# A change to a kernel

A Trainium2 kernel in raw Bass. Each change is traced through the code before it is run; then its result is given, and at the end why.

## The inputs

From the reference program:

~~~python
D_MODEL = 1024
BATCH = 1
SEQ = 512
DEPTH = 2
DEC_BATCH = 8
DEC_SEQ = 16
PAST_LEN = 256
CHUNK = 64
N_EVEN = (DEPTH + 1) // 2
N_ODD = DEPTH // 2
RMS_EPS = 1e-6
LN_EPS = 1e-5
CONF_DIM = 512
CONF_WIDTH = 31
SSD_HEADS = 8
SSD_HEAD_DIM = 64
SSD_DIM = SSD_HEADS * SSD_HEAD_DIM
SSD_STATE = 128
SSD_GROUPS = 2
SSD_CONV = 4
SSD_XBC = SSD_DIM + 2 * SSD_GROUPS * SSD_STATE
SSD_CHUNK = CHUNK
EV_PROJ = 2 * CONF_DIM + SSD_DIM + SSD_XBC + SSD_HEADS
EV_MIX = CONF_DIM + SSD_DIM
SC_DIM = 512
SC_WIDTH = 3
FOX_HEADS = 8
FOX_HEAD_DIM = 64
FOX_DIM = FOX_HEADS * FOX_HEAD_DIM
Q_BLOCK = 128
OD_PROJ = 3 * SC_DIM + 3 * FOX_DIM + FOX_HEADS
OD_MIX = SC_DIM + FOX_DIM
MEM_TOKENS = 256
MEM_HEADS = 4
MEM_HEAD_DIM = 128
MEM_DIM = MEM_HEADS * MEM_HEAD_DIM
FFN_DIM = -(-8 * D_MODEL // (3 * 256)) * 256
kernel_name = 'hybrid_stream_encoder_step'
~~~

The reference program's inputs, by name, type and shape:

~~~text
x_prompt: float32 [1, 512, 1024]
x_sample: float32 [8, 16, 1024]
state_conf_conv: float32 [1, 8, 30, 512]
state_ssd_conv: float32 [1, 8, 3, 1024]
state_ssd: float32 [1, 8, 8, 64, 128]
state_sconv: float32 [1, 8, 2, 512]
cache_fox_k: float32 [1, 8, 256, 8, 64]
cache_fox_v: float32 [1, 8, 256, 8, 64]
cache_fox_logf: float32 [1, 8, 256, 8]
cache_mem_k: float32 [2, 8, 256, 4, 128]
cache_mem_v: float32 [2, 8, 256, 4, 128]
mem_prompt: float32 [1, 256, 1024]
norm_mix_g: float32 [2, 1024]
norm_cross_g: float32 [2, 1024]
norm_mem_g: float32 [2, 1024]
norm_ffn_g: float32 [2, 1024]
ev_w_in: float32 [1, 1024, 2568]
ev_w_out: float32 [1, 1024, 1024]
conf_dw_w: float32 [1, 31, 512]
conf_dw_b: float32 [1, 512]
conf_ln_g: float32 [1, 512]
conf_ln_b: float32 [1, 512]
ssd_conv_w: float32 [1, 4, 1024]
ssd_conv_b: float32 [1, 1024]
ssd_dt_bias: float32 [1, 8]
ssd_a_log: float32 [1, 8]
ssd_d: float32 [1, 8]
ssd_norm_g: float32 [1, 512]
od_w_in: float32 [1, 1024, 3080]
od_w_out: float32 [1, 1024, 1024]
sconv_w: float32 [1, 3, 512]
fox_q_norm_g: float32 [1, 64]
fox_k_norm_g: float32 [1, 64]
fox_f_bias: float32 [1, 8]
xa_wq: float32 [2, 1024, 512]
xa_wk: float32 [2, 1024, 512]
xa_wv: float32 [2, 1024, 512]
xa_wo: float32 [2, 512, 1024]
xa_q_norm_g: float32 [2, 128]
xa_k_norm_g: float32 [2, 128]
ffn_w1: float32 [2, 1024, 2816]
ffn_w3: float32 [2, 1024, 2816]
ffn_w2: float32 [2, 2816, 1024]
~~~

## The kernel

This version passes the check below. Parts that the changes do not touch are left out, as marked.

~~~python
from contextlib import ExitStack
import numpy as np
import concourse.bass as bass
from concourse import mybir
F32 = mybir.dt.float32
F32R = mybir.dt.float32r
ALU = mybir.AluOpType
ACT = mybir.ActivationFunctionType
AX_X = mybir.AxisListType.X
P = 128
D = 1024
KD = D // P
SEQ, REQ, STEP = 512, 8, 16
NS = REQ * STEP
T = SEQ + NS
PAST = 256
HID = 2816
KH = HID // P
HALF = KH // 2
KS = 6
CONF, CW = 512, 31
XBC, XW = 1024, 4
SC, SW = 512, 3
NH = 8
HD = 64
MH, MT = 4, 256
CPROMPT, CREQ = CW - 1 + SEQ, CW - 1 + STEP
CONF_ROW = CPROMPT + REQ * CREQ
XPROMPT, XREQ = XW - 1 + SEQ, XW - 1 + STEP
XBC_ROW = XPROMPT + REQ * XREQ
SPROMPT, SREQ = SW - 1 + SEQ, SW - 1 + STEP
SC_ROW = SPROMPT + REQ * SREQ
NCH = T // P
NSEG = SEQ // P + REQ
KALL = PAST + STEP
NEG = -1e30
RING = 4
WCH = 2048
LAYERS = 2
CONST = {}
def _place(table, name, n):
    table[name] = (table.get("_", 0), n)
    table["_"] = table.get("_", 0) + n
# ... lines 44 to 46 left out
PAR = {}
# ... lines 48 to 53 left out
SCAN_TILES = 5 * (NCH - 1) + 4 + REQ
TILE = {}
# ... lines 56 to 62 left out
TILE0 = {k: v[0] for k, v in TILE.items() if k != "_"}
APPLIED, NORM, _a, _m = {}, [], 0, 0
# ... lines 65 to 70 left out
    APPLIED[_n] = _a
    NORM.append((_c == 0, _m if _c == 0 else _a))
def summed(m):
    return m + 1 + (4 if m >= 24 else 0)
CHUNKS, CHUNK, PIECE0 = [], {}, {"_": 0}
def _chunks(name, count, width, ends):
    CHUNK[name] = len(CHUNKS)
    CHUNKS.extend(("w_" + name, i, width, ends(i)) for i in range(count))
def _pairs(tile):
    return lambda i: TILE0[tile] + 2 * i + 2
def _cross_ffn(l):
    _chunks("q" + l, 2, WCH, _pairs("q" + l))
    _chunks("wo" + l, 4, 4 * 256, _pairs("wo" + l))
    for half in "ab":
        for name in ("up" + l + half, "down" + l + half):
            PIECE0[name] = PIECE0["_"]
            count, width = (HALF, WCH) if name[0] == "u" else (KD, HALF * P)
            PIECE0["_"] += 2 * count
            _chunks(name, count, width, lambda i: -(PIECE0[name] + 2 * i + 2))
# ... lines 90 to 103 left out
FOX_ITEMS = [(h, qt) for h in range(NH) for qt in range(4)]
NFOX = 4 * NH + REQ
NX = 10
SCALE_X = 128 ** -0.5
def build(nc, dram):
    ctx = ExitStack()
    with ctx:
        def sb(name, shape):
            return ctx.enter_context(nc.sbuf_tensor(name, shape, F32))
        def sem(name):
            return ctx.enter_context(nc.semaphore(name))
        const = sb("const", [P, CONST["_"]])
        par = sb("par", [P, PAR["_"]])
        def cst(name, rows=P):
            o, n = CONST[name]
            return const[0:rows, o:o + n]
        def pr(name, i=0, rows=P):
            o = PAR[name][0] + i
            return par[0:rows, o:o + 1]
# ... lines 123 to 135 left out
        ARENA = 24064
        with nc.sbuf_tensor("h", [P, KD, T], F32) as h:
            with nc.sbuf_tensor("arena", [P, ARENA], F32) as arena:
                pass
        hs = ctx.enter_context(nc.sbuf_tensor("h_split", [P, 2, KD, T], F32R))
        gs = ctx.enter_context(nc.sbuf_tensor("g_split", [P, 2, HALF, T], F32R))
        ws = ctx.enter_context(nc.sbuf_tensor("w_split", [P, 2, 2, KD * P], F32R))
        assert 2 * KD * T + 2 * HALF * T + 4 * KD * P <= KD * T + ARENA
        class Region:
            def __init__(self, at=0):
                self.at = at
            def __call__(self, *shape, rows=P):
                n = int(np.prod(shape))
                v = arena[0:rows, self.at:self.at + n]
                self.at += n
                assert self.at <= ARENA, self.at
                names = "abcd"[:len(shape)]
                if len(shape) > 1:
                    v = v.rearrange(f"p ({' '.join(names)}) -> p {' '.join(names)}",
                                    **{c: s for c, s in zip(names[1:], shape[1:])})
                return v
# ... lines 157 to 182 left out
        cgu = r(4, SC_ROW)
# ... lines 184 to 205 left out
        G = [ctx.enter_context(nc.psum_tensor(f"G{i}", [P, 1024], F32)) for i in range(2)]
        S = ctx.enter_context(nc.psum_tensor("S", [P, 2, 512], F32))
        Q = ctx.enter_context(nc.psum_tensor("Q", [P, 2, 512], F32))
        QF = Q[:, :, :].rearrange("p a b -> p (a b)")
        HT = T // 2
        GF = [G[i][:, 512 - HT:512 + HT] for i in range(2)]
# ... lines 212 to 216 left out
        tile_done = sem("tile_done")
# ... lines 218 to 224 left out
        applied = sem("applied")
# ... lines 226 to 238 left out
        CONV_OUTS = 8 + 16
        SCAN_OUTS = CONV_OUTS + 2 + 2
        ODD_OUTS = SCAN_OUTS + 8 + 3
        def tile_wait(eng, n):
            eng.wait_ge(tile_done, n + 1)
        def read_wait(eng, n):
            eng.wait_ge(read[n % 2], n // 2 + 1)
        def padded(buf, j, pad, prompt, req, off):
            a = buf[:, j, off:off + SEQ]
            b = buf[:, j, prompt:prompt + REQ * req].rearrange("p (r t) -> p r t", r=REQ)
            return a, b[:, :, off:off + STEP]
        def raw_tile(k):
            return (tmp, sq)[k // 2 % 2][:, k % 2, :]
        def piece(name, u, s):
            up = name[0] == "u"
            w = ring[:, (CHUNK[name] + u) % RING, 0:WCH if up else HALF * P]\
                .rearrange("p (k n) -> p k n", k=KD if up else HALF)
            src = w[:, :, s * P:(s + 1) * P] if up else w[:, s * KS:HALF if s else KS]
            KT = src.shape[1]
            parts = [ws[:, s, part, 0:KT * P].rearrange("p (k n) -> p k n", k=KT) for part in range(2)]
            return src, parts[0], parts[1]
        def runs(ap):
            return ap.rearrange("p (r t) -> p r t", r=REQ)
# ... lines 262 to 266 left out
            def load(c, idx, free):
                array, _, width, _ = CHUNKS[c]
                if free is not None:
                    done, count = free
                    sp.wait_ge(done, count)
                sp.dma_start(ring[:, c % RING, 0:width], dram[array][idx].rearrange("a p n -> (a p) n"))\
                    .then_inc(chunk_in[c % RING], 16)
            def slot_free(c):
                if c < RING:
                    return None
                count = CHUNKS[c - RING][3]
                return (tile_done, count) if count > 0 else (split, -count)
# ... lines 279 to 297 left out
        def _(pool):
            stores = [0]
            def store(dst, src):
                pool.dma_start(dst, src).then_inc(outs, 16)
                stores[0] += 1
            def stores_landed():
                pool.wait_ge(outs, 16 * stores[0])
# ... lines 305 to 312 left out
            for j in range(4):
                read_wait(pool, TILE0["glu"] + 2 * j + 1)
                store(dram["o_conf_p"][:, j], aglu[:, j, SEQ:SEQ + CW - 1])
                store(dram["o_conf_s"][:, j], aglu[:, j, CPROMPT:].rearrange(
# ... lines 317 to 339 left out
            store(dram["o_ssd_p"], hT)
            read_wait(pool, last)
            read_wait(pool, last - 1)
            store(dram["o_ssd_s"], h0T)
            stores_landed()
            assert stores[0] == SCAN_OUTS
            def cross_caches(l, after):
                tile_wait(pool, after)
                for n in range(4):
                    pool.dma_start(xkc[:, n], dram["mem_k"][l, n]).then_inc(xcache_in[n], 16)
                    pool.dma_start(xvc[:, n], dram["mem_v"][l, n]).then_inc(xcache_in[n], 16)
            cross_caches(0, TILE0["evout"])
            tile_wait(pool, TILE0["cgu"])
            for j in range(4):
                pool.dma_start(cgu[:, j, SPROMPT:].rearrange("p (r t) -> p r t", r=REQ)[:, :, 0:SW - 1],
                               dram["sc_state"][:, j]).then_inc(sc_in, 16)
            pool.dma_start(flog[:, :, 0:PAST], dram["fox_logf"]).then_inc(flog_in, 16)
            def fox_caches(rq):
                if rq >= 2:
                    pool.wait_ge(S_done, 2 * NCH + NX + 4 * NH + rq - 1)
                pool.dma_start(kc[:, rq % 2], dram["fox_k"][rq]).then_inc(keys_in[rq % 2], 16)
                if rq >= 2:
                    tile_wait(pool, TILE0["fo"] + 4 * NH + rq - 2)
                pool.dma_start(vc[:, rq % 2], dram["fox_v"][rq]).then_inc(values_in[rq % 2], 16)
            fox_caches(0)
            fox_caches(1)
            pool.wait_ge(sc_in, 16 * 4)
            for j in range(4):
                read_wait(pool, TILE0["cgu"] + 2 * j + 1)
                store(dram["o_sc_p"][:, j], cgu[:, j, SEQ:SEQ + SW - 1])
                store(dram["o_sc_s"][:, j], cgu[:, j, SPROMPT:].rearrange(
                    "p (r t) -> p r t", r=REQ)[:, :, STEP:])
            pool.wait_ge(applied, APPLIED["fqk.7"])
            store(dram["o_fk"], fqk[:, 4:8, :])
            for c in range(NCH):
                read_wait(pool, TILE0["fv"] + c)
            store(dram["o_fv"], fv)
            pool.wait_ge(f_ready, 1)
            store(dram["o_fl"], fl)
            for rq in range(2, REQ):
                fox_caches(rq)
            stores_landed()
            assert stores[0] == ODD_OUTS
            cross_caches(1, TILE0["odout"] + 7)
            for j in range(KD):
                read_wait(pool, TILE0["down1b"] + j)
                store(dram["o_y"][:, j], x[:, j, :])
            stores_landed()
        @block.tensor
        def _(pe):
            nsq, nready, nstat = [0], [0], [0]
            nS, nQ = [0, 0], [0, 0]
            def mm(out, lhsT, rhs, start, stop, **kw):
                return nc.tensor.matmul(out, lhsT, rhs, start=start, stop=stop, **kw)
            def chunk(c):
                pe.wait_ge(chunk_in[c % RING], 16 * (c // RING + 1))
                return c % RING
            def begin(n, before=None):
                pe.wait_ge(read[n % 2], n // 2 if before is None else before)
                return G[n % 2]
            def project(n, wslot, col, KT, rhs, before=None, start=0, cols=256, stop=True, width=T):
                out = begin(n, before) if start == 0 else G[n % 2]
                wide = min(512, width)
                for k in range(KT):
                    w = ring[:, wslot, k * cols + col:k * cols + col + P]
                    first, last = k == 0 and start == 0, k == KT - 1 and stop
                    m = mm(out[:, 0:wide], w, rhs(start + k)[:, 0:wide], first, last)
                    if width > 512:
                        m = mm(out[:, 512:width], w, rhs(start + k)[:, 512:width], first, last)
                if stop:
                    m.then_inc(tile_done, 1)
            def split_product(n, slot, p, KT, rhs, before=None, normed=None, start=0, stop=True):
                if start == 0:
                    begin(n, before)
                out = GF[n % 2]
                pe.wait_ge(split, p + 1)
                for k in range(KT):
                    if normed is not None:
                        pe.wait_ge(applied, normed + k)
                    for wpart, xpart in ((0, 0), (0, 1), (1, 0)):
                        w = ws[:, slot, wpart, k * P:(k + 1) * P]
                        for f in range(2):
                            fr = slice(f * HT, (f + 1) * HT)
                            m = mm(out[:, fr], w, rhs[:, xpart, start + k, fr],
                                   k == 0 and start == 0 and wpart + xpart == 0,
                                   stop and k == KT - 1 and wpart == 1)
                m.then_inc(tile_done if stop else half_used, 1)
            def rows(buf):
                return lambda k: buf[:, k, :]
            def stat(k, tiles, ones, width=T, src=None):
                if k == 0:
                    pe.wait_ge(stat_read, nstat[0])
                    for b in range(2):
                        pe.wait_ge(Q_read[b], nQ[b])
                    nstat[0] += 1
                if src is None:
                    pe.wait_ge(sq_ready, nready[0] + 1)
                    src = sq[:, nready[0] % 2, :]
                    nready[0] += 1
                wide = min(512, width)
                m = mm(QF[:, 0:wide], ones, src[:, 0:wide], k == 0, k == tiles - 1)
                if width > 512:
                    m = mm(QF[:, 512:width], ones, src[:, 512:width], k == 0, k == tiles - 1)
                m.then_inc(sq_used, 1)
            def fill_S(b):
                pe.wait_ge(S_read[b], nS[b])
                nS[b] += 1
            def fill_Q(b):
                pe.wait_ge(Q_read[b], nQ[b])
                nQ[b] += 1
            pe.wait_ge(const_in, 32)
            ones, ident = cst("ones"), cst("ident")
            def projections(name, tiles, KT, rhs, cols=256, after=None):
                for n in range(tiles):
                    if n % 2 == 0:
                        s = chunk(CHUNK[name] + n // 2)
                    project(TILE0[name] + n, s, n % 2 * P, KT, rhs, cols=cols)
                    if after:
                        after(n)
            def lagged_stat(n):
                if n:
                    stat(n - 1, KD, ones)
            def narrow(name, wname):
                out = begin(TILE0[name])
                o = PAR[wname][0]
                for k in range(KD):
                    w = par[:, o + k * NH:o + (k + 1) * NH]
                    mm(out[0:NH, 0:512], w, h[:, k, 0:512], k == 0, k == KD - 1)
                    m = mm(out[0:NH, 512:T], w, h[:, k, 512:T], k == 0, k == KD - 1)
                m.then_inc(tile_done, 1)
            def frame_major(n, lhs, sa, sc):
                out = begin(n)
                for k in range(KD):
                    mm(out[:, 0:256], lhs(k), ring[:, sa, k * 256:(k + 1) * 256], k == 0, k == KD - 1,
                       skip_group_check=True)
                    m = mm(out[:, 256:512], lhs(k), ring[:, sc, k * 256:(k + 1) * 256], False, k == KD - 1,
                           skip_group_check=True)
                m.then_inc(tile_done, 1)
            for k in range(KD):
                stat(k, KD, ones)
            pe.wait_ge(applied, APPLIED["mix0"])
            projections("glu", 8, KD, rows(h),
                        after=lambda n: n == 1 and [stat(k, KD, ones, MT) for k in range(KD)])
            for l in range(LAYERS):
                for n in range(4):
                    if n % 2 == 0:
                        s = chunk(CHUNK[f"mk{l}"] + n // 2)
                    project(TILE0[f"mk{l}"] + n, s, n % 2 * P, KD, lambda k, l=l: memh[:, l, k, :], width=MT)
                    if n:
                        stat(0, 1, ones, MT)
                stat(0, 1, ones, MT)
                sa, sc = chunk(CHUNK[f"mv{l}"]), chunk(CHUNK[f"mv{l}"] + 1)
                for m2 in range(2):
                    frame_major(TILE0[f"mv{l}"] + m2, lambda k: memh[:, l, k, m2 * P:(m2 + 1) * P], sa, sc)
# ... lines 494 to 502 left out
            for v in range(2):
                for c in range(NCH):
                    at = (v * NCH + c) * NH
                    m = nc.tensor.transpose(out[:, at:at + NH], dtb[:, 1 + v, c * P:(c + 1) * P],
                                            ident[0:NH, 0:NH])
            m.then_inc(tile_done, 1)
            out = begin(n + 1)
            mm(out[:, 0:NSEG * NH], ones[0:NH, :], cdiag[:, :, :].rearrange("p a b -> p (a b)"), True, True)\
                .then_inc(tile_done, 1)
            for k in range(4):
                stat(k, 4, ones)
# ... lines 514 to 516 left out
            for c in range(NCH):
# ... lines 518 to 520 left out
                for j in range(4):
                    m = nc.tensor.transpose(out[:, j * P:(j + 1) * P], xbcc[:, j, fr], ident)
                m.then_inc(tile_done, 1)
                out = begin(n + 1)
                for j in range(2):
                    m = nc.tensor.transpose(out[:, j * P:(j + 1) * P], xbcc[:, 4 + j, fr], ident)
                m.then_inc(tile_done, 1)
                if c == 0:
                    pe.wait_ge(stat_read, nstat[0])
# ... lines 530 to 552 left out
                for hh in range(NH):
                    e = hh % 2
                    m = mm(out[64 * e:64 * e + 64, hh // 2 * P:(hh // 2 + 1) * P],
                           xdt[:, hh * HD:(hh + 1) * HD], Pm[:, hh, :], True, True, skip_group_check=True)
                m.then_inc(tile_done, 1)
                out = begin(n + 3)
                if run:
# ... lines 560 to 565 left out
                else:
# ... lines 567 to 570 left out
                    for j in range(4):
                        m = mm(out[:, j * P:(j + 1) * P], hT[:, j * P:(j + 1) * P], xbcc[:, 6 + j // 2, fr],
                               True, True)
                m.then_inc(tile_done, 1)
                pe.wait_ge(xdte_ready, c + 1)
                read_wait(pe, n + 1)
                for k in range(REQ if run else 1):
                    out = begin(n + 4 + k)
                    for gr in range(2):
                        b = bmask[:, k, gr * P:(gr + 1) * P] if run else btok[:, gr * P:(gr + 1) * P]
                        m = mm(out[:, gr * 256:(gr + 1) * 256], b, xdte[:, gr * 256:(gr + 1) * 256], True, True)
                    m.then_inc(tile_done, 1)
                n += 5
            for gr in range(2):
                for k in range(2):
                    stat(k, 2, ones)
            def cross_and_ffn(l):
                stat(KD - 1, KD, ones)
                pe.wait_ge(applied, APPLIED[f"cross{l}"])
                projections(f"q{l}", 4, KD, rows(h), after=lambda n: n and stat(0, 1, ones))
                stat(0, 1, ones)
                pe.wait_ge(applied, APPLIED[f"q{l}.3"])
                pe.wait_ge(stat_read, nstat[0])
                def scores(it):
                    b = it % 2
                    fill_S(b)
                    if it >= 8:
                        pe.wait_ge(qblk_ready, 1 if l == 0 else 2 + REQ)
                    for sl in range(2):
                        o = S[:, b, sl * MT:(sl + 1) * MT]
                        if it < 8:
                            qt, hh = it // 2, 2 * (it % 2) + sl
# ... lines 603 to 611 left out
                def transposes(it):
                    b = it % 2
                    fill_Q(b)
                    pe.wait_ge(prob_ready, (NX + NFOX) * l + it + 1)
                    for k in range(4):
                        m = nc.tensor.transpose(Q[:, b, k * P:(k + 1) * P],
                                                xP[:, b, k // 2, k % 2 * P:(k % 2 + 1) * P], ident)
                    m.then_inc(Q_done, 1)
                def values(it):
# ... lines 621 to 623 left out
                    for sl in range(2):
# ... lines 625 to 631 left out
                        for e in range(2):
                            for hh in range(MH):
                                at = e * 64 + hh * STEP
                                for kh in range(2):
                                    m = mm(out[:, sl * P + at:sl * P + at + STEP],
                                           xvc[:, pair, e, kh, hh * P:(hh + 1) * P],
                                           xPT[:, b, 2 * sl + kh, at:at + STEP], kh == 0, kh == 1)
                    m.then_inc(tile_done, 1)
                for it in range(NX + 2):
                    if it < NX:
# ... lines 642 to 648 left out
                projections(f"wo{l}", 8, 4, rows(xo), after=lagged_stat)
                stat(KD - 1, KD, ones)
                for half in "ab":
                    t0, p0 = TILE0[f"up{l}{half}"], PIECE0[f"up{l}{half}"]
                    first = APPLIED[f"ffn{l}"] - KD + 1 if half == "a" else None
                    for j in range(2):
                        split_product(t0 + j, j, p0 + j, KD, hs, normed=first if j == 0 else None)
                    with pe.Fori(1, HALF) as i:
                        for j in range(2):
                            split_product(t0 + j, j, i * 2 + (p0 + j), KD, hs, before=i + (t0 + j) // 2)
                    t0, p0 = TILE0[f"down{l}{half}"], PIECE0[f"down{l}{half}"]
                    read_wait(pe, t0 - 1)
                    with pe.Fori(0, KD // 2) as i:
                        for j in range(2):
                            n, p = t0 + j, i * 4 + (p0 + 2 * j)
                            split_product(n, 0, p, KS, gs, before=i + n // 2, stop=False)
                            split_product(n, 1, p + 1, HALF - KS, gs, start=KS)
            pe.wait_ge(mixed, 4)
            pe.wait_ge(applied, APPLIED["gn1"])
            projections("evout", 8, KD, rows(h), after=lagged_stat)
            cross_and_ffn(0)
            for k in range(KD):
                stat(k, KD, ones)
            pe.wait_ge(applied, APPLIED["mix1"])
            projections("cgu", 8, KD, rows(h))
            narrow("f", "wf")
            projections("gb", 4, KD, rows(h))
            projections("fqk", 8, KD, rows(h), after=lambda n: n and stat(0, 1, cst("half")))
            stat(0, 1, cst("half"))
            sa, sc = chunk(CHUNK["fv"]), chunk(CHUNK["fv"] + 1)
            for c in range(NCH):
                frame_major(TILE0["fv"] + c, lambda k: h[:, k, c * P:(c + 1) * P], sa, sc)
            pe.wait_ge(applied, APPLIED["fqk.7"])
            read_wait(pe, TILE0["fv"] + NCH - 2)
            read_wait(pe, TILE0["fv"] + NCH - 1)
            pe.wait_ge(fcum_ready, 1)
            pe.wait_ge(stat_read, nstat[0])
# ... lines 686 to 719 left out
            def fox_tiles(it):
                return FOX_ITEMS[it][1] + 1 if it < 4 * NH else 3
            def fox_transposes(it):
                b = it % 2
                fill_Q(b)
                pe.wait_ge(prob_ready, NX + it + 1)
                for k in range(fox_tiles(it)):
                    m = nc.tensor.transpose(Q[:, b, k * P:(k + 1) * P], fP[:, b, k * P:(k + 1) * P], ident)
                m.then_inc(Q_done, 1)
            def fox_values(it):
                b = it % 2
                out = begin(TILE0["fo"] + it)
                pe.wait_ge(Q_read[b], nQ[b])
                kt = fox_tiles(it)
                if it < 4 * NH:
                    hh = FOX_ITEMS[it][0]
                    e = hh % 2
                    for k in range(kt):
                        m = mm(out[64 * e:64 * e + 64, 0:P], fv[:, k, hh * HD:(hh + 1) * HD], fPT[:, b, k, :],
                               k == 0, k == kt - 1)
                else:
                    rq = it - 4 * NH
                    pe.wait_ge(values_in[rq % 2], 16 * (rq // 2 + 1))
                    for j in range(4):
                        for k in range(kt):
                            v = vc[:, rq % 2, k, j * P:(j + 1) * P] if k < 2 else fv[:, 4, j * P:(j + 1) * P]
                            m = mm(out[:, j * 32:(j + 1) * 32], v, fPT[:, b, k, j * 32:(j + 1) * 32],
                                   k == 0, k == kt - 1)
                m.then_inc(tile_done, 1)
            for it in range(NFOX + 2):
                if it < NFOX:
# ... lines 751 to 760 left out
        def _(act):
            nsq, nsum, nstat, nself = [0], [0], [0], [0]
            def A(*a, **k):
                return nc.scalar.activation(*a, **k)
            def own(ins):
                ins.then_inc(act_self, 1)
                nself[0] += 1
                act.wait_ge(act_self, nself[0])
            def square(src, width=T):
                if nsq[0] >= 2:
                    act.wait_ge(sq_used, summed(nsq[0] - 2))
                A(sq[:, nsq[0] % 2, 0:width], src, ACT.Square).then_inc(sq_ready, 1)
                nsq[0] += 1
            def sums(tiles):
                nsum[0] += tiles
                act.wait_ge(sq_used, nsum[0])
                m = nstat[0]
                if m >= 2:
                    by_pool, count = NORM[m - 2]
                    act.wait_ge(mk_applied if by_pool else applied, count)
                nstat[0] += 1
                return rstd[:, m % 2, :]
            def inv_std(tiles, scale, eps=0, width=T):
                r = sums(tiles)[:, 0:width]
                A(r, QF[:, 0:width], ACT.Ln, scale=scale, bias=small[:, eps:eps + 1]).then_inc(stat_read, 1)
                act.wait_ge(stat_read, nstat[0])
                A(r, r, ACT.Exp, scale=-0.5).then_inc(rstd_ready, 1)
            def evacuate(dst, n, func=ACT.Copy, width=T):
                tile_wait(act, n)
                A(dst, G[n % 2][:, 0:width], func).then_inc(read[n % 2], 1)
            def head_norms(dst, n0, tiles, scale, width=T):
                for j in range(tiles):
                    evacuate(dst(j), n0 + j, width=width)
                    read_wait(act, n0 + j)
                    square(dst(j), width)
                    if j:
                        inv_std(1, scale, width=width)
                inv_std(1, scale, width=width)
            def high_part(name, u, s, done, count, i=0):
                c = CHUNK[name] + u
                if s == 0:
                    act.wait_ge(chunk_in[c % RING], i * 16 + 16 * (c // RING + 1))
                act.wait_ge(done, count)
                src, hi, _ = piece(name, u, s)
                A(hi, src, ACT.Copy).then_inc(high, 1)
            def residual_squares(name, after=None):
                for j in range(KD):
                    read_wait(act, TILE0[name] + j)
                    square(x[:, j, :])
                    if after:
                        after(j)
                inv_std(KD, 1.0 / D)
# ... lines 813 to 818 left out
            for j in range(4):
                if j >= 2:
                    read_wait(act, t0 + 2 * (j - 2) + 1)
                evacuate(tmp[:, j % 2, :], t0 + 2 * j, ACT.Sigmoid)
                if j == 0:
# ... lines 824 to 844 left out
            A(dtb[:, 2, :], dtb[:, 2, :], ACT.Ln, bias=small[0:NH, 2:3]).then_inc(dt_log, 1)
            act.wait_ge(applied, APPLIED["mem"])
            for j in range(4):
                evacuate(zs[:, j, :], TILE0["z"] + j, ACT.Silu)
# ... lines 849 to 856 left out
            A(decay[:, :, :].rearrange("p a b -> p (a b)"), G[n % 2][:, 0:NSEG * NH], ACT.Exp)\
                .then_inc(read[n % 2], 1)
            act.wait_ge(applied, APPLIED["mean"])
            for k in range(4):
                square(acc[:, k, :])
            inv_std(4, 1.0 / CONF, eps=1)
            act.wait_ge(applied, APPLIED["var"])
            for k in range(4):
                A(h[:, k, :], acc[:, k, :], ACT.Silu, scale=pr("lng", k), bias=pr("lnb", k)).then_inc(mixed, 1)
# ... lines 866 to 888 left out
            def cross_and_ffn(l):
                act.wait_ge(outs, 16 * (ODD_OUTS if l else SCAN_OUTS))
                head_norms(lambda j: xq[:, j, :], TILE0[f"q{l}"], 4, 1.0 / P)
                first = (NX + NFOX) * l
                def exps(it):
                    b, i = it % 2, first + it
                    act.wait_ge(neg_ready, i + 1)
                    act.wait_ge(Q_done, 2 * NCH + i - 1)
                    for sl in range(2):
                        m = A(xP[:, b, sl, :], S[:, b, sl * MT:(sl + 1) * MT], ACT.Exp, scale=SCALE_X,
                              bias=stats[:, b, 2 + sl:3 + sl], accum_out=stats[:, b, 4 + sl:5 + sl])
                    m.then_inc(S_read[b], 1)
                def turned(it):
                    b, i = it % 2, first + it
                    act.wait_ge(Q_done, 2 * NCH + i + 1)
                    if it >= 2:
                        tile_wait(act, TILE0[f"xo{l}"] + it - 2)
                    A(xPT[:, b, :, :].rearrange("p a b -> p (a b)"), Q[:, b, :], ACT.Copy)\
                        .then_inc(Q_read[b], 1)
                for it in range(NX + 1):
                    if it < NX:
                        exps(it)
                    if it:
                        turned(it - 1)
                residual_squares(f"wo{l}", lambda j: j == 5 and [
                    high_part(f"up{l}a", 0, s, tile_done, TILE0[f"wo{l}"] + 1) for s in range(2)])
                for k in range(KD):
                    act.wait_ge(h_raw, KD * l + k + 1)
                    A(hs[:, 0, k, :], raw_tile(k), ACT.Copy).then_inc(h_hi, 1)
                def gate(j, n, step=0):
                    act.wait_ge(read[(n + 1) % 2], step * RING + (n - 3) // 2 + 1)
                    act.wait_ge(tile_done, step * (2 * RING) + n + 1)
                    A(tmp[:, j % 2, :], GF[n % 2], ACT.Silu).then_inc(read[n % 2], 1)
                for half in "ab":
                    up, down = f"up{l}{half}", f"down{l}{half}"
                    t0 = TILE0[up]
                    def tiles(u, i=0):
                        for s in range(2):
                            n = t0 + 2 * u + s
                            if s == 0:
                                gate(u, n, i)
                            nxt = (up, u + 1) if u < HALF - 1 else (down, 0)
                            high_part(*nxt, s, tile_done, i * (2 * RING) + n + 1, i)
                    with act.Fori(0, HALF // RING) as i:
                        for u in range(RING):
                            tiles(u, i)
                    for u in range(HALF // RING * RING, HALF):
                        tiles(u)
                    for j in range(KD):
                        nxt = (down, j + 1) if j < KD - 1 else (f"up{l}b", 0)
                        if j < KD - 1 or half == "a":
                            high_part(*nxt, 0, half_used, KD * (2 * l + (half == "b")) + j + 1)
                            high_part(*nxt, 1, tile_done, TILE0[down] + j + 1)
            residual_squares("evout")
            cross_and_ffn(0)
            residual_squares("down0b")
            t0 = TILE0["cgu"]
            for j in range(4):
                if j >= 2:
                    read_wait(act, t0 + 2 * (j - 2) + 1)
                evacuate(tmp[:, j % 2, :], t0 + 2 * j)
            act.wait_ge(f_abs, 1)
            own(A(tmp[0:NH, 1, :], tmp[0:NH, 1, :], ACT.Exp, scale=-1.0))
            A(tmp[0:NH, 1, :], tmp[0:NH, 1, :], ACT.Ln, bias=small[0:NH, 2:3]).then_inc(f_log, 1)
            head_norms(lambda j: fqk[:, j, :], TILE0["fqk"], 8, 1.0 / HD)
            for c in range(NCH):
                evacuate(fv[:, c, :], TILE0["fv"] + c, width=512)
            def fox_width(it):
                return (FOX_ITEMS[it][1] + 1) * P if it < 4 * NH else 384
            def fox_exps(it):
                b, i, w = it % 2, NX + it, fox_width(it)
                act.wait_ge(neg_ready, i + 1)
                act.wait_ge(Q_done, 2 * NCH + i - 1)
                A(fP[:, b, 0:w], S[:, b, 0:w], ACT.Exp, bias=stats[:, b, 2:3],
                  accum_out=stats[:, b, 4:5]).then_inc(S_read[b], 1)
            def fox_turned(it):
                b, i, w = it % 2, NX + it, fox_width(it)
                act.wait_ge(Q_done, 2 * NCH + i + 1)
                if it >= 2:
                    tile_wait(act, TILE0["fo"] + it - 2)
                A(fPT[:, b, :, :].rearrange("p a b -> p (a b)")[:, 0:w], Q[:, b, 0:w], ACT.Copy)\
                    .then_inc(Q_read[b], 1)
# ... lines 971 to 978 left out
        def _(dve):
            v = nc.vector
            nself, nnorm = [0], [0]
            def own(ins):
                ins.then_inc(dve_self, 1)
                nself[0] += 1
                dve.wait_ge(dve_self, nself[0])
            def norm(pairs, gain, width=T):
                m = nnorm[0]
                dve.wait_ge(rstd_ready, m + 1)
                for j, (dst, src) in enumerate(pairs):
                    v.scalar_tensor_tensor(out=dst, in0=src, scalar=gain(j), in1=rstd[:, m % 2, 0:width],
                                           op0=ALU.mult, op1=ALU.mult).then_inc(applied, 1)
                nnorm[0] += 1
            def norm_x(name):
                norm([(h[:, k, :], x[:, k, :]) for k in range(KD)], lambda k: pr(name, k))
            def add_residual(name, after=None):
                for j in range(KD):
                    n = TILE0[name] + j
                    tile_wait(dve, n)
                    v.tensor_tensor(x[:, j, :], x[:, j, :], G[n % 2][:, 0:T], ALU.add)\
                        .then_inc(read[n % 2], 1)
                    if after:
                        after(j)
            def low_part(name, u, s, i=0):
                dve.wait_ge(high, i * (2 * RING) + (PIECE0[name] + 2 * u + s + 1))
                src, hi, lo = piece(name, u, s)
                v.tensor_tensor(lo, src, hi.bitcast(F32), ALU.subtract).then_inc(split, 1)
# ... lines 1007 to 1029 left out
            dve.wait_ge(small_ready, 2)
            read_wait(dve, TILE0["glu"] + 5)
            read_wait(dve, TILE0["glu"] + 7)
            dst = [d for j in range(4) for d in (acc[:, j, 0:SEQ], runs(acc[:, j, SEQ:T]))]
            for i, d in enumerate(dst):
# ... lines 1035 to 1094 left out
            for k in range(4):
                v.tensor_tensor(acc[:, k, :], acc[:, k, :], rstd[:, m % 2, :], ALU.subtract).then_inc(applied, 1)
            n = TILE0["tok"]
            tile_wait(dve, n)
# ... lines 1099 to 1101 left out
            for k in range(4):
                v.tensor_tensor(acc[:, k, :], acc[:, k, :], rstd[:, (m + 1) % 2, :], ALU.mult).then_inc(applied, 1)
            nnorm[0] += 2
            read_wait(dve, n)
# ... lines 1106 to 1162 left out
            def cross_and_ffn(l):
# ... lines 1164 to 1166 left out
                for j in range(4):
                    norm([(xq[:, j, :],) * 2], lambda _: pr(f"xq{l}"))
                dve.wait_ge(applied, APPLIED[f"q{l}.3"])
                for hh in range(MH):
                    ins = v.tensor_copy(xqb[:, :, hh * 80:hh * 80 + STEP], runs(xq[:, hh, SEQ:T]))
                ins.then_inc(qblk_ready, 1)
                first = (NX + NFOX) * l
                def maxima(it):
                    b, i = it % 2, first + it
                    dve.wait_ge(S_done, 2 * NCH + i + 1)
                    own(v.tensor_reduce(stats[:, b, 0:2], S[:, b, :].rearrange("p (s m) -> p s m", s=2),
                                        AX_X, ALU.max))
                    v.tensor_scalar(stats[:, b, 2:4], stats[:, b, 0:2], -SCALE_X, None, ALU.mult)\
                        .then_inc(neg_ready, 1)
                def normalise(it):
                    b, i = it % 2, first + it
                    dve.wait_ge(S_read[b], NCH + i // 2 + 1)
                    own(v.reciprocal(stats[:, b, 6:8], stats[:, b, 4:6]))
                    v.tensor_tensor(xP[:, b, :, :], xP[:, b, :, :],
                                    stats[:, b, 6:8].unsqueeze(2).broadcast_to([P, 2, MT]), ALU.mult)\
                        .then_inc(prob_ready, 1)
# ... lines 1188 to 1213 left out
                for k in range(KD + 1):
                    if k < KD:
                        if k >= 4:
                            dve.wait_ge(applied, APPLIED[f"ffn{l}"] - KD + k - 3)
                        v.scalar_tensor_tensor(out=raw_tile(k), in0=x[:, k, :], scalar=pr(f"ffn{l}", k),
                                               in1=rstd[:, m % 2, :], op0=ALU.mult, op1=ALU.mult).then_inc(h_raw, 1)
                    if k:
                        dve.wait_ge(h_hi, KD * l + k)
                        v.tensor_tensor(hs[:, 1, k - 1, :], raw_tile(k - 1), hs[:, 0, k - 1, :].bitcast(F32),
                                        ALU.subtract).then_inc(applied, 1)
                nnorm[0] += 1
                gf = gs[:, :, :, :].rearrange("p a k t -> p a (k t)")
                def gated_tile(j, n, step=0):
                    at = bass.ds(step * (RING * T) + j * T, T)
                    raw, hi, lo = tmp[:, j % 2, :], gf[:, 0, at], gf[:, 1, at]
                    own = step * (2 * RING) + (nself[0] + 2 * j)
                    dve.wait_ge(read[n % 2], step * RING + n // 2 + 1)
                    dve.wait_ge(tile_done, step * (2 * RING) + n + 2)
                    v.tensor_tensor(raw, raw, GF[(n + 1) % 2], ALU.mult).then_inc(dve_self, 1)
                    dve.wait_ge(dve_self, own + 1)
                    v.tensor_copy(hi, raw).then_inc(dve_self, 1)
                    dve.wait_ge(dve_self, own + 2)
                    v.tensor_tensor(lo, raw, hi.bitcast(F32), ALU.subtract).then_inc(read[(n + 1) % 2], 1)
# ... lines 1237 to 1239 left out
                    def tiles(u, i=0):
                        nxt = (up, u + 1) if u < HALF - 1 else (down, 0)
                        low_part(*nxt, 0, i)
                        gated_tile(u, t0 + 2 * u, i)
                        low_part(*nxt, 1, i)
# ... lines 1245 to 1319 left out
            def fox_queries(rq):
                b = rq % 2
                if rq >= 2:
                    dve.wait_ge(S_done, 2 * NCH + NX + 4 * NH + rq - 1)
                for e in range(2):
                    half = slice(64 * e, 64 * e + 64)
                    v.tensor_copy(qblk[half, b, :].rearrange("p (j s) -> p j s", s=160)
                                  [:, :, STEP * e:STEP * (e + 1)],
                                  fqk[half, 0:4, SEQ + rq * STEP:SEQ + (rq + 1) * STEP])
                v.tensor_tensor(fqd[:, b, :, :], cst("d8", NH).unsqueeze(2).broadcast_to([NH, NH, STEP]),
                                fcr[:, rq, PAST:KALL].unsqueeze(1).broadcast_to([NH, NH, STEP]), ALU.mult)\
                    .then_inc(qblk_ready, 1)
            def fox_width(it):
                return (FOX_ITEMS[it][1] + 1) * P if it < 4 * NH else 384
            def fox_maxima(it):
                b, i = it % 2, NX + it
                dve.wait_ge(S_done, 2 * NCH + i + 1)
                own(v.tensor_reduce(stats[:, b, 0:1], S[:, b, 0:fox_width(it)], AX_X, ALU.max))
                v.tensor_scalar(stats[:, b, 2:3], stats[:, b, 0:1], -1.0, None, ALU.mult).then_inc(neg_ready, 1)
            def fox_normalise(it):
                b, i, w = it % 2, NX + it, fox_width(it)
                dve.wait_ge(S_read[b], NCH + i // 2 + 1)
                own(v.reciprocal(stats[:, b, 6:7], stats[:, b, 4:5]))
                v.tensor_scalar(fP[:, b, 0:w], fP[:, b, 0:w], stats[:, b, 6:7], None, ALU.mult)\
                    .then_inc(prob_ready, 1)
# ... lines 1345 to 1370 left out
def _feature_major(a):
    return a.T.reshape(-1, P, a.shape[0]).transpose(1, 0, 2)
def _cols(a):
    return a.reshape(-1, P).T
def _weights(w, width=256):
    K, N = w.shape
    return w.reshape(K // P, P, N // width, width).transpose(2, 1, 0, 3).reshape(N // width, P, -1)
def _paired(a, b):
    K = a.shape[0]
    return np.stack([a.reshape(K, -1, P), b.reshape(K, -1, P)], axis=2).reshape(K, -1)
def _constants():
    c = np.zeros((P, CONST["_"]), np.float32)
    def put(name, a):
        o = CONST[name][0]
        c[0:a.shape[0], o:o + a.shape[1]] = a
# ... lines 1386 to 1402 left out
def kernel(**inputs):
# ... lines 1404 to 1408 left out
    def put(name, m):
        o = PAR[name][0]
        par[0:m.shape[0], o:o + m.shape[1]] = m
# ... lines 1412 to 1427 left out
    put("fq", np.tile(a["fox_q_norm_g"][0], 2)[:, None])
    put("fk", np.tile(a["fox_k_norm_g"][0], 2)[:, None])
# ... lines 1430 to 1467 left out
        for i, half in enumerate("ab"):
# ... lines 1469 to 1482 left out
    dram = {k[3:]: nc.dram_tensor(k, v.shape, F32, kind="ExternalInput").ap() for k, v in arrays.items()}
    for k, s in out_shapes.items():
        dram[k] = nc.dram_tensor(k, s, F32, kind="ExternalOutput").ap()
# ... lines 1486 to 1508 left out
~~~

## The check

Each version is built for the chip and then run in the instruction-level simulator with its race detector on. The run must end, and the outputs must be finite and agree with the reference within bounds. A version can fail by a data race, a semaphore race, a deadlock, NaN or inf, wrong values, a read of memory that it has not written, or a refusal by the build. The simulator fills memory that was never written with NaN and refuses most reads of bytes that still belong to an earlier tile.

## Change 1, to the kernel above

~~~diff
--- before.py
+++ after.py
@@ -354,15 +354,17 @@
                 pool.dma_start(cgu[:, j, SPROMPT:].rearrange("p (r t) -> p r t", r=REQ)[:, :, 0:SW - 1],
                                dram["sc_state"][:, j]).then_inc(sc_in, 16)
             pool.dma_start(flog[:, :, 0:PAST], dram["fox_logf"]).then_inc(flog_in, 16)
-            def fox_caches(rq):
+            def fox_keys(rq):
                 if rq >= 2:
                     pool.wait_ge(S_done, 2 * NCH + NX + 4 * NH + rq - 1)
                 pool.dma_start(kc[:, rq % 2], dram["fox_k"][rq]).then_inc(keys_in[rq % 2], 16)
+            def fox_values(rq):
                 if rq >= 2:
                     tile_wait(pool, TILE0["fo"] + 4 * NH + rq - 2)
                 pool.dma_start(vc[:, rq % 2], dram["fox_v"][rq]).then_inc(values_in[rq % 2], 16)
-            fox_caches(0)
-            fox_caches(1)
+            for rq in range(2):
+                fox_keys(rq)
+                fox_values(rq)
             pool.wait_ge(sc_in, 16 * 4)
             for j in range(4):
                 read_wait(pool, TILE0["cgu"] + 2 * j + 1)
@@ -376,8 +378,11 @@
             store(dram["o_fv"], fv)
             pool.wait_ge(f_ready, 1)
             store(dram["o_fl"], fl)
+            fox_keys(2)
             for rq in range(2, REQ):
-                fox_caches(rq)
+                if rq + 1 < REQ:
+                    fox_keys(rq + 1)
+                fox_values(rq)
             stores_landed()
             assert stores[0] == ODD_OUTS
             cross_caches(1, TILE0["odout"] + 7)
@@ -397,17 +402,18 @@
             def begin(n, before=None):
                 pe.wait_ge(read[n % 2], n // 2 if before is None else before)
                 return G[n % 2]
-            def project(n, wslot, col, KT, rhs, before=None, start=0, cols=256, stop=True, width=T):
-                out = begin(n, before) if start == 0 else G[n % 2]
+            def project(n, wslot, col, KT, rhs, cols=256, width=T, normed=None):
+                out = begin(n)
                 wide = min(512, width)
                 for k in range(KT):
+                    if normed is not None:
+                        pe.wait_ge(applied, normed + k)
                     w = ring[:, wslot, k * cols + col:k * cols + col + P]
-                    first, last = k == 0 and start == 0, k == KT - 1 and stop
-                    m = mm(out[:, 0:wide], w, rhs(start + k)[:, 0:wide], first, last)
+                    first, last = k == 0, k == KT - 1
+                    m = mm(out[:, 0:wide], w, rhs(k)[:, 0:wide], first, last)
                     if width > 512:
-                        m = mm(out[:, 512:width], w, rhs(start + k)[:, 512:width], first, last)
-                if stop:
-                    m.then_inc(tile_done, 1)
+                        m = mm(out[:, 512:width], w, rhs(k)[:, 512:width], first, last)
+                m.then_inc(tile_done, 1)
             def split_product(n, slot, p, KT, rhs, before=None, normed=None, start=0, stop=True):
                 if start == 0:
                     begin(n, before)
@@ -449,11 +455,12 @@
                 nQ[b] += 1
             pe.wait_ge(const_in, 32)
             ones, ident = cst("ones"), cst("ident")
-            def projections(name, tiles, KT, rhs, cols=256, after=None):
+            def projections(name, tiles, KT, rhs, cols=256, after=None, norm=None):
+                normed = APPLIED[norm] - KD + 1 if norm else None
                 for n in range(tiles):
                     if n % 2 == 0:
                         s = chunk(CHUNK[name] + n // 2)
-                    project(TILE0[name] + n, s, n % 2 * P, KT, rhs, cols=cols)
+                    project(TILE0[name] + n, s, n % 2 * P, KT, rhs, cols=cols, normed=None if n else normed)
                     if after:
                         after(n)
             def lagged_stat(n):
@@ -477,8 +484,7 @@
                 m.then_inc(tile_done, 1)
             for k in range(KD):
                 stat(k, KD, ones)
-            pe.wait_ge(applied, APPLIED["mix0"])
-            projections("glu", 8, KD, rows(h),
+            projections("glu", 8, KD, rows(h), norm="mix0",
                         after=lambda n: n == 1 and [stat(k, KD, ones, MT) for k in range(KD)])
             for l in range(LAYERS):
                 for n in range(4):
@@ -586,8 +592,7 @@
                     stat(k, 2, ones)
             def cross_and_ffn(l):
                 stat(KD - 1, KD, ones)
-                pe.wait_ge(applied, APPLIED[f"cross{l}"])
-                projections(f"q{l}", 4, KD, rows(h), after=lambda n: n and stat(0, 1, ones))
+                projections(f"q{l}", 4, KD, rows(h), norm=f"cross{l}", after=lambda n: n and stat(0, 1, ones))
                 stat(0, 1, ones)
                 pe.wait_ge(applied, APPLIED[f"q{l}.3"])
                 pe.wait_ge(stat_read, nstat[0])
@@ -658,19 +663,24 @@
                             split_product(t0 + j, j, i * 2 + (p0 + j), KD, hs, before=i + (t0 + j) // 2)
                     t0, p0 = TILE0[f"down{l}{half}"], PIECE0[f"down{l}{half}"]
                     read_wait(pe, t0 - 1)
-                    with pe.Fori(0, KD // 2) as i:
-                        for j in range(2):
-                            n, p = t0 + j, i * 4 + (p0 + 2 * j)
-                            split_product(n, 0, p, KS, gs, before=i + n // 2, stop=False)
-                            split_product(n, 1, p + 1, HALF - KS, gs, start=KS)
+                    def down(j, i=0, before=None):
+                        n, p = t0 + j, i * 4 + (p0 + 2 * j)
+                        split_product(n, 0, p, KS, gs, before=before, stop=False)
+                        split_product(n, 1, p + 1, HALF - KS, gs, start=KS)
+                    if l == 0 and half == "b":
+                        for j in range(KD):
+                            down(j)
+                            lagged_stat(j)
+                        stat(KD - 1, KD, ones)
+                    else:
+                        with pe.Fori(0, KD // 2) as i:
+                            for j in range(2):
+                                down(j, i, before=i + (t0 + j) // 2)
             pe.wait_ge(mixed, 4)
             pe.wait_ge(applied, APPLIED["gn1"])
             projections("evout", 8, KD, rows(h), after=lagged_stat)
             cross_and_ffn(0)
-            for k in range(KD):
-                stat(k, KD, ones)
-            pe.wait_ge(applied, APPLIED["mix1"])
-            projections("cgu", 8, KD, rows(h))
+            projections("cgu", 8, KD, rows(h), norm="mix1")
             narrow("f", "wf")
             projections("gb", 4, KD, rows(h))
             projections("fqk", 8, KD, rows(h), after=lambda n: n and stat(0, 1, cst("half")))
~~~

### Trace

1. The diff, hunk by hunk.
 - Pool queue: `fox_caches` becomes `fox_keys` and `fox_values`. Buffers are `kc`, `vc`; semaphores are `S_done`, `tile_done`, `keys_in`, `values_in`.
 - Pool loop: keys for `rq + 1` are issued before values for `rq`.
 - `project`: `before`, `start` and `stop` go; an optional per-k wait on `applied` arrives.
 - `projections`: `norm` gives `APPLIED[norm] - KD + 1`, used on tile 0 only.
 - `glu`, `q{l}` and `cgu`: the whole-norm wait is replaced by `norm=`.
 - The down projection: for `l == 0`, half `b`, an unrolled loop of 8 tiles with `lagged_stat(j)` between them, then `stat(KD - 1, ...)`. Elsewhere the `Fori` stays. The 8 stats after `cross_and_ffn(0)` go. Touched: G, Q, `sq`, `sq_ready`, `sq_used`, `tile_done`, `half_used`.

2. Pool prefetch. With NCH = 5, NX = 10, NH = 8, `fox_keys(rq)` waits for `S_done >= 10 + 10 + 32 + rq - 1`. For rq = 2 this is 53, the count after request 0's scores. rq = 3 needs 54 (request 1) and rq = 7 needs 58 (request 5). Can `fox_keys(3)` ahead of `fox_values(2)` close a cycle? Its wait needs request 1's scores, whose keys were loaded by the first pair of loads. Values 2 feed item 34, which is later than request 1's scores. For rq = 6, `fox_keys(7)` needs request 5's scores, and keys 5 were issued two steps earlier, in the rq = 4 trip. The issue order is acyclic as far as the waits show; the scores body is left out. Slot reuse in `kc[:, rq % 2]` remains behind the previous reader's `S_done`, and `vc` remains behind `tile_done` of `fo` item 32 + rq - 2. The split itself keeps both guards.

3. The `project` cleanup. Did a caller pass one of the removed arguments? The printed callers are `projections` and the `mk` loop, which pass `cols` or `width` only. `start` was 0 and `stop` was True for them, so the start flag stays at k = 0 and the stop flag at k = KT - 1.

4. Per-k norm waits. `norm_x` issues 8 increments, one for each `h[:, k, :]`, in k order. For a norm ending at A, tile 0 waits for A - 7 + k: A - 7 at k = 0, A - 4 at k = 3, A at k = 7. Each `rhs(k)` is therefore written before it is read. Could tile 1, or `narrow`, read early? They follow tile 0's k = 7 wait on the same engine, and that wait is for all of A. `APPLIED` construction is partly unprinted, but the old waits used the same end value, and `ffn` uses the same start formula. The moved waits cover their reads.

5. Unrolled down indices. The old trip i, j' gave p = p0 + 4i + 2j' and a read count of i + (t0 + j') // 2. The new tile j gives p = p0 + 2j and `n // 2` with n = t0 + j. For j = 0 both give p0. For j = 5 (i = 2, j' = 1) both give p0 + 10. For j = 7 both give p0 + 14. As t0 enters through `n // 2` after an added 2i, the read counts agree: (t0 + 2i + j') // 2 = i + (t0 + j') // 2. The parity of n also agrees, so G banks alternate as before.

6. Who supplies the squares for the interleaved stats? On PE, `lagged_stat(0)` does nothing. After `down(1)`, `lagged_stat(1)` calls `stat(0, KD, ones)`, which executes `pe.wait_ge(sq_ready, nready[0] + 1)`. The square it needs is the first of `residual_squares("down0b")`. Are earlier squares left over? Inside the layer, `head_norms` gives 4 squares for 4 stats and `residual_squares("wo0")` gives 8 for 7 lagged ones plus `stat(KD - 1)`. Earlier squares are consumed in the same pairing, so no spare increment is available.

7. When does the Scalar queue issue that square? Its order is `cross_and_ffn(0)`, then `residual_squares("down0b")`. The end of `cross_and_ffn(0)` for half `b` is:
 `for j in range(KD):` with `high_part(*nxt, 0, half_used, KD * (2 * l + (half == "b")) + j + 1)` and `high_part(*nxt, 1, tile_done, TILE0[down] + j + 1)`.
 For l = 0, half `b` these run for j = 0..6. The half-used targets are 9, 10, 11, ..., 15; the tile targets are TILE0["down0b"] + 1 through + 7. The queue is strict FIFO by the Trainium skill's PSUM page, and the waits are in its instruction stream, so no square can pass them.

8. Counts at the block. Half `a` left `half_used` at 8. `down(0)` raises it to 9 and `tile_done` to TILE0 + 1; `down(1)` raises them to 10 and TILE0 + 2. PE then stands in `stat(0)`. The Scalar queue completes j = 0 and j = 1, and reaches j = 2: `half_used >= 11`. That increment comes only from `down(2)`, which is behind `stat(0)` on PE. PE waits for a square behind j = 2..6 on the Scalar queue. Could DVE free either? `add_residual` releases `read`, but increments neither `sq_ready` nor `half_used` in printed lines. The cycle has no exit.

9. Does `evout` or `wo` have the same shape? Their lagged stats also interleave, but the Scalar queue is already in `residual_squares` there. The only insert is at j == 5 in `wo`, waiting for `tile_done >= TILE0["wo0"] + 1`, long met. The difference is that the down tiles need the Scalar queue to prepare their own weights first. In the old text the 8 stats came after all 8 tiles, so all seven high parts could finish.

10. Weighing. The Pool reorder, the per-k waits and the unrolled indices hold. The cycle of steps 6 to 8 is met on every schedule: PE in `stat(0)` after `down(1)`, the Scalar queue at the high part for down piece u = 3. It comes in layer 0, before the changed `cgu` and the Fox loads. The forecast is a hang in the second down half of layer 0.

Verdict before the run: it deadlocks (chance of passing: 3 in 100).

### Result

The version deadlocked.

~~~text
DeadlockException: Deadlock detected!
simulate(): machine quiescent with 27 timeline(s) still parked — deadlock:
  core 0 I-208: parked on SemWait { wait: SyncWait { sync_type: semaphore, id: 101, ant_name: Some("split"), wait_mode: sem_ge_imm, wait_value: Some(68), wait_reg: None }, receive_overhead_ns: 0 }
  core 0 I-2895: parked on SemWait { wait: SyncWait { sync_type: semaphore, id: 124, ant_name: Some("sq_ready"), wait_mode: sem_ge_imm, wait_value: Some(53), wait_reg: None }, receive_overhead_ns: 29 }
  core 0 I-467: parked on SemWait { wait: SyncWait { sync_type: semaphore, id: 113, ant_name: Some("tile_done"), wait_mode: sem_ge_imm, wait_value: Some(158), wait_reg: None }, receive_overhead_ns: 8 }
  core 0 I-6687: parked on SemWait { wait: SyncWait { sync_type: semaphore, id: 102, ant_name: Some("half_used"), wait_mode: sem_ge_imm, wait_value: Some(11), wait_reg: None }, receive_overhead_ns: 8 }
  core 0 I-8654: parked on SemWait { wait: SyncWait { sync_type: semaphore, id: 100, ant_name: Some("high"), wait_mode: sem_ge_imm, wait_value: Some(67), wait_reg: None }, receive_overhead_ns: 7 }
[cut]
~~~

## Trying a fix

Step 8 found it: PE is parked on `sq_ready` 53, the first down0b square, and the Scalar queue on `half_used` 11. DVE's `high` 67 is 60 + 2 * 3 + 1, piece `u = 3`. The squares can be issued between the high parts, one tile behind.

~~~diff
--- before.py
+++ after.py
@@ -950,7 +950,12 @@
                             high_part(*nxt, 0, half_used, KD * (2 * l + (half == "b")) + j + 1)
                             high_part(*nxt, 1, tile_done, TILE0[down] + j + 1)
+                        if l == 0 and half == "b" and j:
+                            read_wait(act, TILE0[down] + j - 1)
+                            square(x[:, j - 1, :])
             residual_squares("evout")
             cross_and_ffn(0)
-            residual_squares("down0b")
+            read_wait(act, TILE0["down0b"] + KD - 1)
+            square(x[:, KD - 1, :])
+            inv_std(KD, 1.0 / D)
             t0 = TILE0["cgu"]
             for j in range(4):
~~~

Square j - 1 follows both high parts of `u = j + 1`, which need only `down(j)`; PE needs that square just after `down(j)`. Its `sq` slot was freed by `stat(j - 3)`. Seven squares in the loop and one after it keep the count at eight. DVE's left-out order is a risk, but `down(j + 1)` already needs residual j - 1 read. A hidden fault in the per-k waits or the Fox loads remains possible. Chance of passing: 90 in 100.

The patched version passed the check.

The run confirms that the patch cures the cycle in the simulator; the patched version was not run on a chip. Nothing of the change is undone. The added `read_wait` holds back no later high part: the next one needs `down(j + 1)`, which already waits for that tile's read. The square itself does now go ahead of those high parts. At j = 1 and 2 there is no `stat(j - 3)`: in the printed lines the `sq` slots then last held raw tiles 6 and 7 of `ffn0`, which were read before the first up tile ended. At j = 7 the trip has no high part before its square. The Pool and per-k hunks were not tested alone.

## Why change 1 failed

A wait can be met only if its increment does not lie, in another engine's own stream, behind a wait that needs the first engine to go on. Step 7 took the Scalar queue's order from the Trainium skill's PSUM page. Before the change all 8 stats stood after `cross_and_ffn(0)`, so no down tile waited for a square. A chip would hang too, since the same semaphore waits cannot be met; not run there.

The trace in hindsight. The forecast was right; steps 6 to 8 decided it, and step 8's `half_used >= 11` is the printed value. Recounted: the Scalar targets run 9 to 15, down0b starts at piece 60, Pool targets are 53 for rq = 2 and 58 for rq = 7, and the unrolled p offsets 10 and 14 agree with the old loop. The patched version keeps the key prefetch, the per-k `applied` waits and the unrolled tiles, and it passed with all of them together; no run tested one alone. Step 2 leaned on the left-out scores body and step 4 on partly unprinted `APPLIED` construction; both said so. Step 9's seven high parts are seven trips of two `high_part` calls each; its argument does not depend on that count.

To carry over. When a wait is moved earlier in one engine's stream, check that the increment it needs does not stand, in the producing engine's stream, behind a wait that is met, directly or through other engines, only by work the first engine issues after the moved wait. Here the moved wait is the one on `sq_ready` in `stat(0)`, and the wait in front of the square is `half_used >= 11`.
